# Tanh of a 4096×4096 matrix product plus a column bias

A Trainium2 kernel in Tile, and a series of changes to it. Each change is traced through the code, then its result is given.

Most of the output is computed as 61 items; an item takes one 256-row pair, or half of the contraction for two pairs, against a 1024-column block, and forms its 2×2 quadrants from the seven products `m1` to `m7`. A short opening computes the first three pairs of column block 0 with ordinary products. TensorE multiplies fp16 tiles into eight PSUM banks, `nc.vector` forms operand sums and combines results, `nc.scalar` copies and applies tanh, `nc.gpsimd` loads `b` and nearly all of `a`, and `nc.sync` stores most results and moves reused tiles through DRAM. Items start seven slots apart, with their products at offsets 0, 2, 4, 5, 6, 8 and 10, and `work` places most preparation steps in a slot. In column blocks 1 to 3 `twice` splits `m3` and `m4` of two neighbouring items once more, with `e6` and `e7` written over quarters of `d3` and `d4`; dependencies follow the order in which the code touches each tile, and each pool tag has a fixed number of slots.

## The reference

~~~python
import numpy as np
def setup_inputs():
    m, k, n = 4096, 4096, 4096
    return {
        "a": np.random.randn(m, k).astype(np.float32),
        "b": np.random.randn(k, n).astype(np.float32),
        "bias": np.random.randn(n).astype(np.float32),
    }
def reference(a: np.ndarray, b: np.ndarray, bias: np.ndarray) -> np.ndarray:
    return np.tanh(np.matmul(a, b) + bias)
import numpy as _np_drawn
_drawn = setup_inputs
def setup_inputs():
    _np_drawn.random.seed(43460892)
    return _drawn()
~~~

## The kernel

This version passes the check below.

~~~python
from contextlib import ExitStack
import concourse.bass as bass
import concourse.tile as tile
from concourse import mybir
from concourse._compat import with_exitstack
from concourse.bass import ds
P = 128
QP = 32
NB = 512
NCW = 2 * NB
T = 16
TB = 4
TP = T // 2
PLAIN = 3
WARM = 8
fp32 = mybir.dt.float32
fp16 = mybir.dt.float16
bf16 = mybir.dt.bfloat16
ADD = mybir.AluOpType.add
SUB = mybir.AluOpType.subtract
MUL = mybir.AluOpType.mult
TANH = mybir.ActivationFunctionType.Tanh
COPY = mybir.ActivationFunctionType.Copy
PRODUCTS = {
    0: ("m2", "s2", "b11"),
    2: ("m5", "s5", "b22"),
    4: ("m3", "a11", "d3"),
    5: ("m1", "s1", "d1"),
    6: ("m4", "a22", "d4"),
    8: ("m6", "s6", "e6"),
    10: ("m7", "s7", "e7"),
}
SLOTS = 7
LEAD = 3
FIRST = {0: 6, 2: 0, 4: 4, 5: 5, 6: 2, 8: 8, 10: 10}
LAST = (ds(0, 384), ds(384, 128))
TWICE = {1: ("m3", "m4"), 2: ("m3", "m4"), 3: ("m3", "m4")}
TWO = {"m3": ("a11", "d3", "c", 0), "m4": ("a22", "d4", "d", 1)}
PLACE = {
    "m3": {"s2": 0, "s5": 1, "s1": 2, "s6": 3, "s7": 0},
    "m4": {"s2": 1, "s5": 2, "s1": 0, "s6": 3, "s7": 1},
}
OVER = {"e6": (0, 1), "e7": (1, 0)}
HALF = (ds(0, NB // 2), ds(NB // 2, NB // 2))
QUADS = ("a11", "a12", "a21", "a22")
ORDER = "ABCCBAABCCBAABCCBAABCCBA"
ROWS = {"A": (0, 1), "B": (2, 3), "C": (4, 5)}
CTILES = (("e7_2", "e6_2"), ("e7_3", "e6_3"))
@with_exitstack
def kernel_body(
    ctx: ExitStack,
    tc: tile.TileContext,
    a: bass.AP,
    b: bass.AP,
    bias: bass.AP,
    out: bass.AP,
):
    nc = tc.nc
    M, K = a.shape
    K2, N = b.shape
    assert (M, K, K2, N) == (4096, 4096, 4096, 4096)
    NC = N // NCW
    NP = M // (2 * P)
    KQ = K // 4
    singles = ctx.enter_context(tc.tile_pool(name="singles", bufs=1))
    bops = ctx.enter_context(tc.tile_pool(name="bops", bufs=1))
    quads = ctx.enter_context(tc.tile_pool(name="quads", bufs=2))
    sums = ctx.enter_context(tc.tile_pool(name="sums", bufs=3))
    wide = ctx.enter_context(tc.tile_pool(name="wide", bufs=8))
    temps = ctx.enter_context(tc.tile_pool(name="temps", bufs=2))
    outs = ctx.enter_context(tc.tile_pool(name="outs", bufs=3))
    psum = ctx.enter_context(tc.tile_pool(name="psum", bufs=1, space=bass.MemoryType.PSUM))
    dram = ctx.enter_context(tc.tile_pool(name="dram", bufs=1, space=bass.MemoryType.DRAM))
    ctx.enter_context(tc.manual_schedule())
    def tt(out_, in0, in1, op):
        nc.vector.tensor_tensor(out=out_, in0=in0, in1=in1, op=op)
    zeros = singles.tile([P, NB], fp16, name="zeros")
    ident = singles.tile([P, P], fp16, name="ident")
    scratch = [dram.tile([P, 4, T, P], fp16, name=f"scratch_{i}") for i in range(NP)]
    def bank(n, s, what):
        two = items[n][2] is not None
        if what == "w":
            return banks[5 + 2 * (n % 2)]
        if what == "z":
            return banks[4 + 2 * (n % 2) + (s if two else 0)]
        return banks[(0 if what == "d" else 2) + (s if two else n % 2)]
    items = []
    for c in range(NC):
        order = list(range(NP)) if c % 2 == 0 else list(range(NP - 1, -1, -1))
        duo = tuple(order[:2])
        if c > 0:
            items += [(c, duo, 0, True), (c, duo, 1, True)]
        items += [(c, (i,), None, False) for i in order[2 if c else PLAIN:-2]]
        duo = tuple(reversed(order[-2:]))
        if c < NC - 1:
            items += [(c, duo, 0, False), (c, duo, 1, False)]
        else:
            items += [(c, (i,), None, False) for i in order[-2:]]
    early = {*range(5, NP)}
    partner, twos = {}, {}
    for c in TWICE:
        alone = [
            n for n, item in enumerate(items)
            if item[0] == c and item[2] is None and (c > 1 or item[1][0] in early)
        ]
        alone = alone[: len(alone) // 2 * 2]
        partner.update(zip(alone[::2], alone[1::2]))
        twos.update({n: [i for i in TWICE[c] if i == "m3" or n > alone[1]] for n in alone})
    second = {v: k for k, v in partner.items()}
    def by_two(n, what):
        return what in twos.get(n, ())
    def again(n):
        return items[n][3]
    def stays(n):
        return n + 2 < len(items) and items[n + 2][3]
    def natural(n):
        c, pairs, part, _ = items[n]
        return not again(n) and (c == 0 or (c == 1 and pairs[0] not in early))
    def kept(n):
        c, pairs, part, _ = items[n]
        return natural(n) and (c == 1 or pairs[0] in early)
    nat, aset = {}, {}
    def load_nat(n, r):
        c, pairs, part, _ = items[n]
        for u in range(2):
            if n < LEAD:
                tl = wide.tile([P, 4, KQ // 2], fp16, name="nat", tag="wide")
                for q in (0, 2, 1, 3):
                    src = a[ds((2 * pairs[0] + r) * P, P), ds(q * KQ + u * KQ // 2, KQ // 2)]
                    nc.gpsimd.dma_start(
                        out=tl[ds(q * QP, QP), :, :],
                        in_=src.rearrange("(mb p) k -> p mb k", p=QP),
                    )
            elif part is None:
                tl = wide.tile([P, 2, KQ], fp16, name="nat", tag="wide")
                for q in (0, 2, 1, 3):
                    src = a[ds((2 * pairs[0] + r) * P + u * 2 * QP, 2 * QP), ds(q * KQ, KQ)]
                    nc.gpsimd.dma_start(
                        out=tl[ds(q * QP, QP), :, :],
                        in_=src.rearrange("(mb p) k -> p mb k", p=QP),
                    )
            else:
                tl = wide.tile([P, 4, KQ // 2], fp16, name="nat", tag="wide")
                for q in (0, 2, 1, 3):
                    src = a[ds((2 * pairs[u] + r) * P, P), ds(q * KQ + part * KQ // 2, KQ // 2)]
                    nc.gpsimd.dma_start(
                        out=tl[ds(q * QP, QP), :, :],
                        in_=src.rearrange("(mb p) k -> p mb k", p=QP),
                    )
            nat[n, r, u] = tl
    def quad(n, name):
        if name not in aset[n]:
            aset[n][name] = quads.tile([P, T, P], fp16, name=name, tag=name)
        return aset[n][name]
    def transpose(dst, src, lowest):
        nb, tb = src.shape[2], src.shape[3] // QP
        split = [(0, nb, "P mb b (t x) -> P mb b t x")]
        if lowest:
            split = [(0, 1, "P mb b (x t) -> P mb b t x"), (1, nb - 1, split[0][2])]
        for b0, n, order in split:
            if n:
                nc.vector.transpose(
                    dst[:, ds(b0 * tb, n * tb), :].rearrange(
                        "P (b t) (mb p) -> P mb b t p", t=tb, p=QP
                    ),
                    src[:, :, ds(b0, n), :].rearrange(order, t=tb),
                )
    def turn(n, name, u):
        c, pairs, part, _ = items[n]
        r, h = int(name[1]) - 1, int(name[2]) - 1
        src = nat[n, r, u].rearrange("P mb (b h k) -> P mb b h k", h=2, k=TB * QP)[:, :, :, h, :]
        if part is None and n >= LEAD:
            dst = quad(n, name)[:, :, ds(u * 2 * QP, 2 * QP)]
        else:
            dst = quad(n, name)[:, ds(u * TP, TP), :]
        transpose(dst, src, h == 0 and not part and not (u and n < LEAD))
    def stored(n, name):
        c, pairs, part, _ = items[n]
        i = QUADS.index(name)
        if part is None:
            return [(quad(n, name), scratch[pairs[0]][:, i, :, :])]
        return [
            (quad(n, name)[:, ds(s * TP, TP), :], scratch[p][:, i, ds(part * TP, TP), :])
            for s, p in enumerate(pairs)
        ]
    def keep(n, name):
        if kept(n):
            for here, there in stored(n, name):
                nc.sync.dma_start(out=there, in_=here)
    def fetch(n, name):
        for here, there in stored(n, name):
            nc.sync.dma_start(out=here, in_=there)
    def asum(n, name, half=None):
        s = aset[n]
        x, y = {
            "s2": ("a21", "a22"), "s5": ("a12", "a11"), "s1": ("a22", "a11"),
            "s6": ("a21", "a11"), "s7": ("a22", "a12"),
        }[name]
        over = {"s6": "a21", "s7": "a12"}.get(name)
        if half == 1:
            pass
        elif over is None or stays(n):
            s[name] = sums.tile([P, T, P], fp16, name=name, tag="sum")
        else:
            s[name] = s[over]
        ts_ = ds(0, T) if half is None else ds(half * TP, TP)
        tt(s[name][:, ts_], s[x][:, ts_], s[y][:, ts_], SUB)
    bop, raw = {}, {}
    side = bops.tile([P, TB, NCW], fp16, name="side", tag="side")
    def new_bop(name, blk):
        if blk == 0 and name in ("b11", "e6"):
            bop[name, blk] = side[:, :, ds(0 if name == "b11" else NB, NB)]
        else:
            bop[name, blk] = bops.tile([P, TB, NB], fp16, name=f"{name}_{blk}", tag=f"{name}_{blk}")
        return bop[name, blk]
    def load_b(dst, c, blk, h, j, nt=TB):
        off = b.offset + (2 * blk + h) * TB * QP * N + c * NCW + j * NB
        dx, dt = (1, QP) if h or blk else (TB, 1)
        for t in range(0, TB, nt):
            for q in (0, 2, 1, 3):
                src = bass.AP(
                    tensor=b.tensor, offset=off + (q * KQ + t * dt) * N,
                    ap=[[dx * N, QP], [dt * N, nt], [1, NB]],
                )
                nc.gpsimd.dma_start(out=dst[ds(q * QP, QP), ds(t, nt)], in_=src)
    def load_raw(name, c, blk):
        raw[name, blk] = wide.tile([P, TB, NB], fp16, name=name, tag="wide")
        nt = TB // 2 if c == 2 and name == "b21" else TB
        load_b(raw[name, blk], c, blk, *((0, 1) if name == "b12" else (1, 0)), nt)
    def load_op(name, c, blk):
        load_b(new_bop(name, blk), c, blk, *((0, 0) if name == "b11" else (1, 1)))
    def bsum(name, blk):
        x, y, op = {
            "d3": ("b12", "b22", ADD), "d1": ("b11", "b22", SUB), "d4": ("b11", "b21", ADD),
            "e6": ("b11", "b12", ADD), "e7": ("b21", "b22", ADD),
        }[name]
        x, y = (bop[i, blk] if (i, blk) in bop else raw[i, blk] for i in (x, y))
        tt(new_bop(name, blk), x, y, op)
    bias_bc = singles.tile([P, NCW], fp32, name="bias_bc")
    def load_bias(c):
        nb = NB if c == NC - 1 else NCW
        for n0 in range(0, NCW, nb):
            src = bias[ds(c * NCW + n0, nb)]
            nc.sync.dma_start(
                out=bias_bc[:, ds(n0, nb)],
                in_=bass.AP(tensor=src.tensor, offset=src.offset, ap=[[0, P], *src.ap]),
            )
    def bias_parts():
        x = bops.tile([2 * QP, 2, NB], fp32, name="x", tag="d1_1")
        parts = bops.tile([2 * QP, 3, NB], bf16, name="parts", tag="d4_1")
        pick = bops.tile([2 * QP, 2, P], bf16, name="pick", tag="e6_1")
        nc.vector.memset(zeros, 0.0)
        nc.vector.memset(ident, 1.0)
        nc.vector.memset(x[:, 0], 0.0)
        nc.sync.dma_start(out=x[::QP, 0], in_=bias[:NCW].rearrange("(j n) -> j n", n=NB))
        nc.vector.memset(pick, 0.0)
        for j in range(2):
            nc.vector.memset(pick[ds(j * QP, 1), j], 1.0)
        return x, parts, pick
    def split_bias(i, x, parts, pick):
        if i == 0:
            nc.vector.tensor_scalar(
                out=parts[:, 0], in0=x[:, 0], scalar1=3e38, scalar2=-3e38,
                op0=mybir.AluOpType.min, op1=mybir.AluOpType.max,
            )
            tt(x[:, 1], x[:, 0], parts[:, 0], SUB)
        else:
            nc.vector.tensor_copy(parts[:, 1], x[:, 1])
            tt(parts[:, 2], x[:, 1], parts[:, 1], SUB)
    def spread_bias(x, parts, pick):
        ps = [psum.tile([P, NB], fp32, name="spread", tag=f"ps_{4 + j}") for j in range(2)]
        for i in range(3):
            for j in range(2):
                nc.tensor.matmul(ps[j], pick[:, j], parts[:, i], start=i == 0, stop=i == 2)
        for j in range(2):
            nc.scalar.copy(bias_bc[:, ds(j * NB, NB)], ps[j])
    state, asides = {}, {}
    def last_product(n, left, right):
        c, (pair,), part, _ = items[n]
        st = state[n, 0]
        for to, half, queue in ((st["v"], LAST[0], nc.sync), (st["w"], LAST[1], nc.scalar)):
            for t in range(T):
                nc.tensor.matmul(
                    to[:, half], aset[n][left][:, t, :], bop[right, t // TB][:, t % TB, half],
                    start=False, stop=t == T - 1, skip_group_check=True,
                )
            o = new_out()
            nc.scalar.activation(o[:, half], to[:, half], TANH)
            queue.dma_start(
                out=out[ds((2 * pair + 1) * P, P), ds(c * NCW + NB + half.start, half.size)],
                in_=o[:, half],
            )
    def product(n, what, left, right):
        c, pairs, part, _ = items[n]
        for s, pair in enumerate(pairs):
            st = state.setdefault((n, s), {})
            where = {"m2": "z", "m5": "z", "m1": "z", "m7": "z", "m3": "c", "m4": "d", "m6": "v"}[what]
            if n < LEAD:
                where = {"m1": "w", "m7": "w"}.get(what, where)
            st[where] = bank(n, s, where)
            ts_ = range(T) if part is None else range(TP)
            for i, t in enumerate(ts_):
                at = aset[n][left][:, t + s * TP, :]
                tb = t if part is None else part * TP + t
                bt = bop[right, tb // TB][:, tb % TB, :]
                nc.tensor.matmul(
                    st[where], at, bt,
                    start=(what == "m2" or n < LEAD and what == "m1") and i == 0, stop=i == len(ts_) - 1,
                    skip_group_check=True,
                )
            if n < LEAD:
                lead_after(n, what, st)
            else:
                after(n, s, what, st)
    def store(o, pair, r, c, j):
        nc.sync.dma_start(
            out=out[ds((2 * pair + r) * P, P), ds(c * NCW + j * NB, NB)], in_=o
        )
    def new_out():
        return outs.tile([P, NB], fp32, name="o", tag="o")
    def result(src, *where):
        o = new_out()
        nc.scalar.activation(o, src, TANH)
        store(o, *where)
    def after(n, s, what, st):
        c, pairs, part, _ = items[n]
        pair = pairs[s]
        first, last = part in (None, 0), part in (None, 1)
        if what == "m2":
            add21 = bias_bc[:, :NB] if first else asides[pair][0]
            add12 = bias_bc[:, NB:] if first else asides[pair][1]
            st["d"] = bank(n, s, "d")
            if by_two(n, "m4"):
                st["ds"] = temps.tile([P, NB], fp32, name="ds", tag="ds")
                tt(st["ds"], st["z"], add21, ADD)
            else:
                tt(st["d"], st["z"], add21, ADD)
            st["s"] = temps.tile([P, NB], fp32, name="s", tag="sc")
            tt(st["s"], st["z"], add12, SUB)
        elif what == "m5":
            st["c"] = bank(n, s, "c")
            if by_two(n, "m3"):
                tt(st["s"], st["z"], st["s"], SUB)
                if n in second:
                    twice_after(n, "m3")
            else:
                tt(st["c"], st["z"], st["s"], SUB)
        elif what == "m3":
            if last:
                st["cs"] = temps.tile([P, NB], fp32, name="cs", tag="sc")
                nc.scalar.copy(st["cs"], st["c"])
                if not first:
                    tt(st["cs"], st["cs"], asides[pair][2], ADD)
                result(st["c"], pair, 0, c, 1)
            else:
                asides[pair] = [
                    tl[:, i]
                    for tl in (wide.tile([P, 2, NB], fp32, name="aside", tag="wide") for _ in range(2))
                    for i in range(2)
                ]
                nc.scalar.copy(asides[pair][1], st["c"])
        elif what == "m1":
            if last:
                st["v"] = bank(n, s, "v")
                if n in partner:
                    twice(n, "m3", 2)
                if n < len(items) - 1:
                    tt(st["v"], st["cs"], st["z"], SUB)
                else:
                    st["w"] = bank(n - 1, s, "z")
                    for to, half in ((st["v"], LAST[0]), (st["w"], LAST[1])):
                        tt(to[:, half], st["cs"][:, half], st["z"][:, half], SUB)
            else:
                st["v"] = bank(n, s, "v")
                nc.scalar.activation(st["v"], st["z"], COPY, scale=-1.0)
        elif what == "m4":
            if last:
                st["ds"] = temps.tile([P, NB], fp32, name="ds", tag="ds")
                nc.scalar.copy(st["ds"], st["d"])
                if not first:
                    tt(st["ds"], st["ds"], asides[pair][3], ADD)
                result(st["d"], pair, 1, c, 0)
            else:
                nc.scalar.copy(asides[pair][0], st["d"])
        elif what == "m6":
            if last:
                result(st["v"], pair, 1, c, 1)
            else:
                nc.scalar.copy(asides[pair][2], st["v"])
        else:
            if last:
                if n in twos and n + 2 < len(items) and not again(n + 2) and not natural(n + 2):
                    fetch(n + 2, "a12")
                o = new_out()
                tt(o, st["ds"], st["z"], SUB)
                nc.scalar.activation(o, o, TANH)
                store(o, pair, 0, c, 0)
            else:
                nc.scalar.activation(asides[pair][3], st["z"], COPY, scale=-1.0)
    lefts, rights, away = [], {}, {}
    def new_right(what, *names):
        for name in names:
            rights[what, name] = wide.tile([P, TP, NB // 2], fp16, name="g", tag="wide")
    def new_lefts():
        lefts[:] = [
            tl[:, ds(i * TP, TP)]
            for tl in (wide.tile([P, T, P], fp16, name="h", tag="wide") for _ in range(2))
            for i in range(2)
        ]
    def quarter(what, r, j, i):
        return bop[TWO[what][1], 2 * r + i][:, :, HALF[j]]
    def twice_right(what, name):
        x, y, op = {
            "d1": ((0, 0), (1, 1), SUB), "d4": ((0, 0), (1, 0), ADD), "d3": ((0, 1), (1, 1), ADD),
            "e6": ((0, 0), (0, 1), ADD), "e7": ((1, 0), (1, 1), ADD),
        }[name]
        over = OVER.get(name)
        for i in range(2):
            if (what, name) in rights:
                to = rights[what, name][:, ds(i * TB, TB)]
            else:
                to = quarter(what, *over, i)
            tt(to, quarter(what, *x, i), quarter(what, *y, i), op)
    def move(what, c, out_):
        for name, (r, j) in OVER.items():
            if out_:
                away[what, c, name] = dram.tile([P, TP, NB // 2], fp16, name=f"away_{what}_{c}_{name}")
            for i in range(2):
                there = away[what, c, name][:, ds(i * TB, TB)]
                here = quarter(what, r, j, i)
                nc.sync.dma_start(*(there, here) if out_ else (here, there))
    def twice_left(n, what, name):
        left = TWO[what][0]
        p, q = ([aset[i][left][:, ds(h * TP, TP)] for h in range(2)] for i in (n, partner[n]))
        x, y = {
            "s2": (q[0], q[1]), "s5": (p[1], p[0]), "s1": (q[1], p[0]),
            "s6": (q[0], p[0]), "s7": (p[1], q[1]),
        }[name]
        tt(lefts[PLACE[what][name]], x, y, SUB)
    def twice_clear(n, what):
        where = TWO[what][2]
        for i, j in ((n, 1), (partner[n], 0)):
            nc.scalar.copy(bank(i, 0, where)[:, HALF[j]], zeros[:, HALF[0]])
    def twice(n, what, group):
        left_, right_, where, wh = TWO[what]
        p, q = bank(n, 0, where), bank(partner[n], 0, where)
        w = banks[5 + 2 * (n % 2)][:, HALF[wh]]
        def one(to, left, right):
            over = OVER.get(right, right)
            for t in range(TP):
                if isinstance(left, str):
                    at = lefts[PLACE[what][left]][:, t]
                else:
                    at = aset[left[0]][left_][:, left[1] * TP + t]
                if (what, right) in rights:
                    bt = rights[what, right][:, t]
                else:
                    bt = quarter(what, *over, t // TB)[:, t % TB]
                nc.tensor.matmul(
                    to, at, bt, start=False, stop=t == TP - 1, skip_group_check=True
                )
        if group == 0:
            one(q[:, HALF[0]], "s2", (0, 0))
            one(p[:, HALF[1]], "s5", (1, 1))
            x = new_out()[:, HALF[0]]
            nc.scalar.copy(x, q[:, HALF[0]])
            tt(w, x, p[:, HALF[1]], ADD)
        elif group == 1:
            one(w, "s1", "d1")
            one(q[:, HALF[0]], (partner[n], 1), "d4")
            one(p[:, HALF[1]], (n, 0), "d3")
            x = new_out()[:, HALF[0]]
            nc.scalar.copy(x, w)
            tt(p[:, HALF[0]], q[:, HALF[0]], x, SUB)
            tt(q[:, HALF[1]], p[:, HALF[1]], x, SUB)
        if group in (2, 3):
            one(p[:, HALF[0]], "s7", "e7")
        if group in (2, 4):
            one(q[:, HALF[1]], "s6", "e6")
        if group in (2, 3):
            twice_after(n, what)
        if group in (2, 4) and what == "m4":
            twice_after(partner[n], what)
    def twice_after(n, what):
        c, (pair,), part, _ = items[n]
        st = state[n, 0]
        if what == "m3":
            st["cs"] = temps.tile([P, NB], fp32, name="cs", tag="sc")
            tt(st["cs"], st["c"], st["s"], ADD)
            result(st["cs"], pair, 0, c, 1)
        else:
            tt(st["ds"], st["ds"], st["d"], ADD)
            result(st["ds"], pair, 1, c, 0)
    def lead_bias(n):
        nc.scalar.copy(bank(n, 0, "d"), bias_bc[:, :NB])
    def set_aside(st):
        st["zs"] = temps.tile([P, NB], fp32, name="zs", tag="sc")
        nc.scalar.copy(st["zs"], st["z"])
    def lead_add(n):
        c, (pair,), part, _ = items[n]
        st = state[n, 0]
        if n == 0:
            set_aside(st)
        tt(st["d"], st["d"], st["zs"], ADD)
        st["ds"] = temps.tile([P, NB], fp32, name="ds", tag="ds")
        nc.scalar.copy(st["ds"], st["d"])
    def lead_after(n, what, st):
        c, (pair,), part, _ = items[n]
        if what == "m2":
            st["c"] = bank(n, 0, "c")
            tt(st["c"], bias_bc[:, NB:], st["z"], SUB)
            if n:
                set_aside(st)
        elif what == "m3":
            st["cs"] = temps.tile([P, NB], fp32, name="cs", tag="sc")
            nc.scalar.copy(st["cs"], st["c"])
            result(st["d"], pair, 1, c, 0)
        elif what == "m1":
            st["v"] = st["c"]
            tt(st["v"], st["cs"], st["w"], SUB)
        elif what == "m5":
            o = new_out()
            tt(o, st["cs"], st["z"], ADD)
            nc.scalar.activation(o, o, TANH)
            store(o, pair, 0, c, 1)
            tt(st["ds"], st["ds"], st["z"], SUB)
        elif what == "m6":
            result(st["v"], pair, 1, c, 1)
        elif what == "m7":
            o = new_out()
            tt(o, st["ds"], st["w"], SUB)
            nc.scalar.activation(o, o, TANH)
            store(o, pair, 0, c, 0)
    work = {}
    def at_slot(slot, f, *args):
        work.setdefault(slot, []).append((f, args))
    def prepare(n):
        s0 = SLOTS * (n - 1)
        part = items[n][2]
        if again(n):
            at_slot(s0, lambda: aset[n].update((i, aset[n - 2][i]) for i in QUADS))
        elif natural(n):
            loads = {0: (-5, -4), 1: (4, 5), 2: (6, 7)}.get(n, (s0 - 7, s0 - 4))
            for r in (1, 0):
                at_slot(loads[1 - r], load_nat, n, r)
                if n == 1 and r:
                    at_slot(loads[0], store_ends, "A")
            turns = {
                0: (("a22", (-2, -1)), ("a21", (-2, -1)), ("a11", (3, 3)), ("a12", (3, 4))),
                1: (("a22", (5, 6)), ("a21", (5, 6)), ("a11", (8, 9)), ("a12", (8, 9))),
                2: (("a22", (10, 10)), ("a21", (12, 12)), ("a11", (14, 14)), ("a12", (15, 15))),
                3: (("a22", (15, 15)), ("a21", (17, 17)), ("a11", (18, 18)), ("a12", (19, 19))),
            }.get(n, [(i, (s0 + x, s0 + y)) for i, (x, y) in {
                "a22": (0, 0), "a21": (2, 2), "a11": (3, 4), "a12": (5, 5)
            }.items()])
            for name, at in turns:
                at_slot(at[0], turn, n, name, 0)
            for name, at in turns:
                at_slot(at[1], turn, n, name, 1)
                if n == 0 and name == "a22":
                    at_slot(-1, asum, n, "s2", 0)
                if n:
                    at_slot(at[1], keep, n, name)
        else:
            behind = n - 2 in partner
            for name, at in (
                ("a22", 1 if behind and by_two(n - 2, "m4") else 0), ("a21", 1),
                ("a11", -1 if n in second else 0 if behind else 2), ("a12", 4),
            ):
                if name != "a12" or n - 2 not in twos:
                    at_slot(s0 + at, fetch, n, name)
        late = stays(n)
        end_ = n == len(items) - 1
        sums_at = {"s2": 4, "s5": 6, "s1": 9}
        sums_at["s6"] = 12 if late else 13 if end_ else 8
        sums_at["s7"] = 15 if late else 12 if end_ else 13
        if n == 0:
            at_slot(-1, asum, n, "s2", 1)
            sums_at = {"s1": 10, "s5": 11, "s6": 12, "s7": 13}
        elif n == 1:
            sums_at = {"s2": 6, "s1": 9, "s5": 9, "s6": 13, "s7": 15}
        elif n == 2:
            sums_at = {"s2": 6, "s1": 8, "s5": 9, "s6": 12, "s7": 13}
        elif n == 3:
            sums_at["s2"] = 3
        elif n - 2 in partner and by_two(n - 2, "m4"):
            sums_at["s2"] = 3
        if n - 2 in twos and n not in twos and part is None:
            sums_at["s5"] = 8
        for name, at in sums_at.items():
            at_slot(s0 + at, asum, n, name)
        if n < LEAD:
            at_slot(s0 + 11, lead_add, n)
            if n:
                at_slot(s0 + 4, lead_bias, n)
    def change(c, part, n):
        s0 = SLOTS * n
        blks = (2 * part, 2 * part + 1)
        for i, blk in enumerate(blks):
            at_slot(s0 + 1, load_op, "b11", c, blk)
            at_slot(s0 + 3, load_op, "b22", c, blk)
            at_slot(s0 + (4 if part else -3), load_raw, "b12", c, blk)
            at_slot(s0 + (8 if part else -2), load_raw, "b21", c, blk)
            s1 = s0 + 2 * part + i
            at_slot(s1 + 8, bsum, "d3", blk)
            at_slot(s1 + 9, bsum, "e6", blk)
            at_slot(s1 + 11, bsum, "d1", blk)
            at_slot(s1 + 12, bsum, "d4", blk)
            at_slot(s1 + 13, bsum, "e7", blk)
    mb = {}
    def opening_b(i, *js):
        for j in js or (0, 1):
            name = f"b{i % 2 + 1}{j + 1}"
            if i % 2 == j:
                load_op(name, 0, i // 2)
            else:
                load_raw(name, 0, i // 2)
    def right(kt, j):
        i, t = divmod(kt, TB)
        name = f"b{i % 2 + 1}{j + 1}"
        return (bop if i % 2 == j else raw)[name, i // 2][:, t, :]
    def down(m, j, k0, k1, fresh=False, stop=False):
        for kt in range(k0, k1):
            nc.tensor.matmul(
                mb[m % 4, j], aq[m, kt // T][:, kt % T, :], right(kt, j),
                start=fresh and kt == k0, stop=stop and kt == k1 - 1, skip_group_check=True,
            )
    aq = {}
    for h in range(2):
        for m in range(4):
            aq[m, h] = quads.tile([P, T, P], fp16, name=f"o{QUADS[m]}", tag=QUADS[m])
        for m in ROWS["C"]:
            aq[m, h] = bops.tile([P, T, P], fp16, name="ao", tag=CTILES[h][m - 4])
    rest = [(temps, "sc"), (temps, "ds"), (outs, "o"), (temps, "sc"), (temps, "ds"), (outs, "o"), (outs, "o")]
    taken = [0]
    def narrow(name):
        pool, tag = rest[taken[0] % len(rest)]
        taken[0] += 1
        return pool.tile([P, NB], fp32, name=name, tag=tag)
    spill = {}
    def put_aside(m, j):
        spill[m, j] = narrow("spill")
        nc.scalar.copy(spill[m, j], mb[m % 4, j])
    def bring_back(m, j):
        nc.scalar.copy(mb[m % 4, j], spill.pop((m, j)))
    def add_bias(m, aside):
        for j in range(2):
            to = spill[m, j] if aside else mb[m, j]
            tt(to, to, bias_bc[:, ds(j * NB, NB)], ADD)
    landed = {}
    def land(key, m, k0, nk, nrow=2):
        tl = sums.tile([P, 4 * nrow, nk * QP], fp16, name="land", tag="sum")
        for q in (0, 2, 1, 3):
            src = a[ds(m * P, nrow * P), ds(q * KQ + k0 * QP, nk * QP)]
            nc.gpsimd.dma_start(
                out=tl[ds(q * QP, QP)], in_=src.rearrange("(mb p) k -> p mb k", p=QP)
            )
        landed[key] = (tl, m, k0, nk)
    def turn_in(key, rows, k0=None, nk=None):
        tl, m0, l0, ln = landed[key]
        k0, nk = (l0, ln) if k0 is None else (k0, nk)
        for m in rows:
            src = tl[:, ds(4 * (m - m0), 4), ds((k0 - l0) * QP, nk * QP)]
            transpose(
                aq[m, k0 // T][:, ds(k0 % T, nk), :],
                src.rearrange("P mb (b k) -> P mb b k", k=min(nk, TB) * QP), k0 == 0,
            )
    def fill(n, w):
        ps = psum.tile([P, NB], fp32, name="warm", tag="ps_3")
        for i in range(n):
            nc.tensor.matmul(
                ps[:, ds(0, w)], zeros[:, :P], zeros[:, :w], start=i == 0, stop=i == n - 1
            )
    first = sums.tile([P, 4, 4, TB * QP], fp16, name="first", tag="sum")
    coarse = [bops.tile([P, 4, TB * QP], fp32, name="coarse", tag=t) for t in ("d3_1", "d3_2")]
    def load_first(m, queue, out_):
        src = a[ds(m * P, P), :].rearrange("p (q k) -> p q k", q=4)[:, :, ds(0, TB * QP)]
        queue.dma_start(out=out_, in_=src)
    load_first(0, nc.sync, coarse[0])
    load_first(1, nc.scalar, coarse[1])
    bias_tiles = bias_parts()
    fill(WARM, NB)
    load_first(2, nc.gpsimd, first[:, 2])
    nc.gpsimd.affine_select(
        out=ident, in_=ident, compare_op=mybir.AluOpType.is_equal, fill=0.0,
        base=0, pattern=[[-1, P]], channel_multiplier=1,
    )
    load_first(3, nc.gpsimd, first[:, 3])
    new_bop("b11", 0)
    raw["b12", 0] = side[:, :, ds(NB, NB)]
    for t in range(0, TB, 2):
        for q in (0, 2, 1, 3):
            src = bass.AP(
                tensor=b.tensor, offset=b.offset + (q * KQ + t) * N,
                ap=[[TB * N, QP], [N, 2], [1, NCW]],
            )
            nc.gpsimd.dma_start(out=side[ds(q * QP, QP), ds(t, 2), :], in_=src)
    land("C0", 4, 0, TP)
    opening_b(1)
    land("B1", 2, TB, TP)
    def turn_first(m, copy):
        if m < 2:
            copy(first[:, m], coarse[m])
        if m == 0:
            split_bias(0, *bias_tiles)
        tp = psum.tile([P, TB, P], fp16, name="tp", tag=f"ps_{4 + m}")
        for t in range(TB):
            nc.tensor.transpose(tp[:, t, :], first[:, m, :].rearrange("P q (x t) -> P t (q x)", t=TB)[:, t], ident)
        for t in range(0, TB, 2):
            copy(aq[m, 0][:, ds(t, 2), :], tp[:, ds(t, 2), :])
    turn_first(0, nc.vector.tensor_copy)
    fill(1, NB)
    turn_first(1, nc.scalar.copy)
    fill(3, NB)
    split_bias(1, *bias_tiles)
    turn_first(2, nc.vector.tensor_copy)
    fill(1, NB)
    turn_first(3, nc.scalar.copy)
    spread_bias(*bias_tiles)
    fill(2, NB)
    land("A1", 0, TB, TP)
    opening_b(2)
    for m in range(4):
        for j in range(2):
            mb[m, j] = psum.tile([P, NB], fp32, name=f"ps_{2 * m + j}", tag=f"ps_{2 * m + j}")
    banks = [mb[i] for i in ((3, 0), (0, 0), (2, 1), (1, 0), (2, 0), (0, 1), (3, 1), (1, 1))]
    ends = {}
    def end(m, j):
        if m in ROWS["C"]:
            if m not in ends:
                ends[m] = wide.tile([P, 2, NB], fp32, name="ends", tag="wide")
            o = ends[m][:, j]
        else:
            ends[m, j] = o = narrow("o") if m in ROWS["B"] or (m, j) == (0, 1) else new_out()
        nc.scalar.activation(o, mb[m % 4, j], TANH)
    def store_ends(g):
        for j in range(2):
            for m in reversed(ROWS[g]):
                nc.gpsimd.dma_start(
                    out=out[ds(m * P, P), ds(j * NB, NB)],
                    in_=ends[m][:, j] if g == "C" else ends[m, j],
                )
    def visit(v):
        g = ORDER[v]
        i = ORDER[:v].count(g)
        rows = ROWS[g]
        across = [(m, j) for j in range(2) for m in rows]
        if v == 0:
            for m in range(4):
                for j in range(2):
                    down(m, j, 0, 2, True)
        if i == 0 and g in "AB":
            for m, j in across:
                down(m, j, 2, TB, stop=True)
                if g == "A":
                    put_aside(m, j)
            return
        leaves = g != "B" and g != ORDER[v + 1]
        if i == 7:
            across = [(m, j) for j in range(2) for m in reversed(rows)]
        for m, j in across if v > 4 else [(m, j) for m in rows for j in range(2)]:
            down(m, j, TB * i, TB * (i + 1), i == 0, leaves or i == 7)
            if i == 7:
                end(m, j)
                if (m, j) == (3, 0):
                    lead_bias(0)
                if g == "B":
                    bring_back(*next(iter(spill)))
            elif leaves:
                put_aside(m, j)
            other = m + 4 if g == "A" else m - 4
            if leaves and i < 7 and (other, j) in spill:
                bring_back(other, j)
    def last_visit(j):
        for m in ROWS["A"]:
            down(m, j, 7 * TB, 8 * TB, stop=True)
            end(m, j)
    for slot, f, *args in (
        (-22, turn_in, "C0", (4, 5)),
        (-21, add_bias, 2, False), (-21, add_bias, 3, False),
        (-20, add_bias, 0, True), (-20, add_bias, 1, True),
        (-20, land, "C2", 4, TP, TP), (-20, opening_b, 3),
        (-19, turn_in, "B1", (2,), TB, 2), (-19, turn_in, "B1", (2,), TB + 2, 2),
        (-19, turn_in, "B1", (3,), TB, TB),
        (-18, turn_in, "A1", (0,), TB, 2), (-18, turn_in, "A1", (0,), TB + 2, 2),
        (-18, turn_in, "A1", (1,), TB, TB), (-18, turn_in, "A1", (0, 1), TP, TB),
        (-17, turn_in, "B1", (2, 3), TP, TB),
        (-17, land, "B3", 2, 3 * TB, TP), (-17, land, "A3", 0, 3 * TB, TP), (-17, opening_b, 4),
        (-17, add_bias, 4, True), (-17, add_bias, 5, True), (-17, bsum, "d4", 0),
        (-16, turn_in, "C2", (4, 5)),
        (-15, land, "C4", 4, T, TP), (-15, opening_b, 5),
        (-15, bsum, "d3", 0), (-15, bsum, "e6", 0), (-14, bsum, "d1", 0), (-14, bsum, "e7", 0),
        (-13, turn_in, "B3", (2, 3), 3 * TB, TB), (-13, turn_in, "B3", (2, 3), T, TB),
        (-13, turn_in, "A3", (0, 1), 3 * TB, TB), (-13, turn_in, "A3", (0, 1), T, TB),
        (-12, land, "B5", 2, 5 * TB, TP), (-12, land, "A5", 0, 5 * TB, TP), (-12, opening_b, 6),
        (-12, bsum, "d4", 1), (-12, bsum, "d3", 1), (-11, bsum, "e6", 1), (-11, bsum, "d1", 1),
        (-10, turn_in, "C4", (4, 5)), (-10, bsum, "e7", 1),
        (-9, land, "C6", 4, 6 * TB, TP), (-9, opening_b, 7),
        (-9, bsum, "d4", 2), (-8, bsum, "d3", 2), (-8, bsum, "e6", 2),
        (-7, turn_in, "B5", (2, 3)), (-7, turn_in, "A5", (0, 1)),
        (-6, land, "AB7", 0, 7 * TB, TB, 4),
        (-6, bsum, "d1", 2), (-6, bsum, "e7", 2),
        (-4, turn_in, "C6", (4, 5)),
        (-3, bsum, "d4", 3), (-3, bsum, "d3", 3), (-3, bsum, "d1", 3),
        (-2, turn_in, "AB7", (2, 3)),
        (0, turn_in, "AB7", (0, 1)), (0, bsum, "e6", 3), (1, bsum, "e7", 3),
        (0, store_ends, "B"), (7, store_ends, "C"),
    ):
        at_slot(slot, f, *args)
    for n in range(len(items)):
        aset[n] = {}
        prepare(n)
    for c in range(1, NC):
        n = next(n for n in range(len(items)) if items[n][0] == c)
        change(c, 0, n - 2)
        change(c, 1, n - 1)
        at_slot(SLOTS * (n - 1) + 3, load_bias, c)
    for c in TWICE:
        s0 = SLOTS * next(n for n in range(len(items)) if items[n][0] == c)
        at_slot(s0 + 10, rights.clear)
        at_slot(s0 + 10, new_right, "m3", "d1", "d4", "d3")
        for i, name in enumerate(("d1", "d4", "d3", "e6", "e7")):
            at_slot(s0 + 10 + i, twice_right, "m3", name)
        at_slot(s0 + 10, new_right, "m4", "d1")
        at_slot(s0 + 14, new_right, "m4", "d4", "d3")
        for at, name in ((15, "d1"), (16, "d4"), (17, "d3"), (28, "e6"), (29, "e7")):
            at_slot(s0 + at, twice_right, "m4", name)
        at_slot(s0 + 14, new_lefts)
        if c < NC - 1:
            s1 = SLOTS * max(n for n in partner if items[n][0] == c)
            for what, there, back in (("m3", 6, 6), ("m4", 10, 14)):
                at_slot(s0 + there, move, what, c, True)
                at_slot(s1 + back, move, what, c, False)
    groups = {}
    for n in partner:
        s0 = SLOTS * n
        for name, at in (("s2", 1), ("s5", 1), ("s1", 2), ("s6", 3), ("s7", 4)):
            at_slot(s0 + at, twice_left, n, "m3", name)
        at_slot(s0 + 2, twice_clear, n, "m3")
        groups[s0 + 2] = (n, "m3", 0)
        groups[s0 + 4] = (n, "m3", 1)
        if by_two(n, "m4"):
            for name, at in (("s2", 4), ("s5", 5), ("s1", 6), ("s6", 6), ("s7", 7)):
                at_slot(s0 + at, twice_left, n, "m4", name)
            at_slot(s0 + 5, twice_clear, n, "m4")
            groups[s0 + 6] = (n, "m4", 0)
            groups[s0 + 7] = (n, "m4", 1)
            if partner[n] == len(items) - 1:
                groups[s0 + 8] = (n, "m4", 3)
                groups[s0 + 13] = (n, "m4", 4)
            else:
                groups[s0 + 8] = (n, "m4", 2)
    for slot in range(1 - len(ORDER), SLOTS * len(items) + 4):
        for f, args in work.get(slot, ()):
            f(*args)
        if slot < 0:
            visit(slot + len(ORDER) - 1)
        elif slot == 3:
            last_visit(0)
            last_visit(1)
        for pos, p in PRODUCTS.items():
            n, r = divmod(slot - pos, SLOTS)
            if r == 0 and 0 <= n < len(items):
                if n < LEAD:
                    product(n, *PRODUCTS[FIRST[pos]])
                elif p[0] in ("m3", "m4") and by_two(n, p[0]):
                    pass
                elif n < len(items) - 1 or p[0] not in ("m6", "m7"):
                    product(n, *p)
                elif p[0] == "m6":
                    product(n, *PRODUCTS[10])
                else:
                    last_product(n, *PRODUCTS[8][1:])
        if slot in groups:
            twice(*groups[slot])
_INS = ['a', 'b', 'bias']
_OUTS = [((4096, 4096), 'float32')]
def kernel(**inputs):
    import numpy as _np
    import concourse.bacc as _bacc
    import concourse.tile as _tile
    from concourse import mybir as _mybir
    from concourse.bass_utils import run_bass_kernel_spmd as _run
    nc = _bacc.Bacc("TRN2", target_bir_lowering=False, num_devices=1)
    arrays, args = {}, []
    for name in _INS:
        a = _np.ascontiguousarray(inputs[name])
        if a.dtype.kind in "iu":
            a = a.astype(_np.int64)
        arrays[f"in_{name}_dram"] = a
        args.append(nc.dram_tensor(f"in_{name}_dram", a.shape, _mybir.dt.from_np(a.dtype), kind="ExternalInput").ap())
    for i, (shape, dtype) in enumerate(_OUTS):
        dt = _mybir.dt.from_np(_np.dtype(dtype))
        args.append(nc.dram_tensor(f"out_{i}_dram", shape, dt, kind="ExternalOutput").ap())
    with _tile.TileContext(nc) as tc:
        kernel_body(tc, *args)
    r = _run(nc, [arrays], core_ids=[0])
    got = tuple(r.results[0][f"out_{i}_dram"] for i in range(len(_OUTS)))
    return got[0]
~~~

## The check

Each version is built for the chip and then run in the instruction-level simulator with its race detector on. The run must end, and the outputs must be finite and agree with the reference within bounds. A version can fail by a data race (a PSUM bank conflict among them), a semaphore race, a deadlock, NaN or inf, wrong values, a read of memory that it has not written, or a refusal by the build. The simulator fills memory that was never written with NaN and refuses most reads of bytes that still belong to an earlier tile. Tile gives a tile its slot at its first write; tiles of one tag take their slots in the order in which the code first writes them, while other ready work may be reordered; a deadlock over slots is found when the kernel is built.

## Change 1, to the kernel above

~~~diff
--- before.py
+++ after.py
@@ -828,7 +828,7 @@
         at_slot(s0 + 14, new_lefts)
         if c < NC - 1:
             s1 = SLOTS * max(n for n in partner if items[n][0] == c)
-            for what, there, back in (("m3", 6, 6), ("m4", 10, 14)):
+            for what, there, back in (("m3", 6, 13 if c == 1 else 6), ("m4", 10, 14)):
                 at_slot(s0 + there, move, what, c, True)
                 at_slot(s1 + back, move, what, c, False)
     groups = {}
~~~

For `c == 1` the change issues the reload of the `m3` quarters, `move("m3", c, False)`, at slot `s1 + 13` in place of `s1 + 6`. Two things are to be checked: whether the reloaded `d3` quarters are written before the first full-width `m3` product after the last pair reads them, and whether every `twice` read of `e6` and `e7` in those quarters precedes the reload.

The last pair of `c == 1` begins at item 21, so `s1` is 147 and the four `nc.sync` reloads are issued in slot 160. Item 22 skips its own `m3` through `by_two`. The next plain `m3` belongs to item 23, in slot 7·23 + 4 = 165, and reads all 512 columns of `bop["d3", 0]` to `bop["d3", 3]`. The reload is traced first on those tiles, so the matmuls wait for its semaphores; the Trainium skill ("DMA: Bandwidth & Descriptors") states that the full count means the data has landed. With `out_` false, `move` creates no tile, so no slot wait is added.

`twice` reads `e6` and `e7` only in groups 2 to 4, and for `m3` the only such call is `twice(n, "m3", 2)` in the `m1` branch of `after`. For items 15, 17, 19 and 21 it runs in slots 110, 124, 138 and 152. Groups 0 and 1 read quarters `(0, 0)` and `(1, 1)` and the `rights` tiles. Every read is traced before slot 160, so the reload waits for all of them.

Verdict: it passes the check.

Result: the version passed the check.

## Change 2, on top of change 1

~~~diff
--- before.py
+++ after.py
@@ -105,7 +105,7 @@
         ]
         alone = alone[: len(alone) // 2 * 2]
         partner.update(zip(alone[::2], alone[1::2]))
-        twos.update({n: [i for i in TWICE[c] if i == "m3" or n > alone[1]] for n in alone})
+        twos.update((n, TWICE[c]) for n in alone)
     second = {v: k for k, v in partner.items()}
     def by_two(n, what):
         return what in twos.get(n, ())
@@ -420,7 +420,10 @@
                 to = rights[what, name][:, ds(i * TB, TB)]
             else:
                 to = quarter(what, *over, i)
-            tt(to, quarter(what, *x, i), quarter(what, *y, i), op)
+            engine = nc.vector
+            engine.tensor_tensor(
+                out=to, in0=quarter(what, *x, i), in1=quarter(what, *y, i), op=op
+            )
     def move(what, c, out_):
         for name, (r, j) in OVER.items():
             if out_:
@@ -823,7 +826,7 @@
             at_slot(s0 + 10 + i, twice_right, "m3", name)
         at_slot(s0 + 10, new_right, "m4", "d1")
         at_slot(s0 + 14, new_right, "m4", "d4", "d3")
-        for at, name in ((15, "d1"), (16, "d4"), (17, "d3"), (28, "e6"), (29, "e7")):
+        for at, name in ((15, "d1"), (16, "d4"), (17, "d3"), (18, "e6"), (19, "e7")):
             at_slot(s0 + at, twice_right, "m4", name)
         at_slot(s0 + 14, new_lefts)
         if c < NC - 1:
~~~

The change sends `m4` of each column block's first pair through `twice` as well, and builds the `m4` operands `e6` and `e7` ten slots earlier. Two things are to be checked: whether every plain `m4` product that needs `d4` precedes the overwrite of its quarters, and whether the first pair's `ds` tile can get a `temps` slot without waiting on a later instruction of the same queue.

In `c == 1`, `s0` is 91. The full-width `m4` products of items 13 and 14 fall in slots 97 and 104, and items 15 and 16 now take `pass` through `by_two`. `e6` and `e7` overwrite their quarters of `d4` in slots 109 and 110, and the reload in slot 161 precedes item 23's `m4` in slot 167. Every plain product finds `d4` intact.

Item 14 covers two pairs, so its `m4` in slot 104 takes two `ds` tiles, all that `bufs=2` allows. Both are last read by `tt(o, st["ds"], st["z"], SUB)` in `m7`, slot 108. Item 15's `m2` comes in slot 105, where `tt(st["ds"], st["z"], add21, ADD)` now needs a third tile.

That instruction waits for a slot which only the slot 108 subtraction frees, and the subtraction stands behind it on `nc.vector`, where `tc.manual_schedule()` keeps the instructions in the order in which the code wrote them. TensorE is held too: item 15's `m5`, slot 107, must not change the `z` bank before the blocked read, and item 14's `m7` is behind it. The circle is closed.

Verdict: it deadlocks.

Result: the version deadlocked.

~~~text
DeadlockException: Deadlock detected!
Tile ds_3768 (needed by I-3769, InstTensorTensor from kernel.py::76) is waiting for a slot of tag 'ds' (without tag= or offset=, a tile's tag is its name) of pool 'temps' (bufs=2); all of that tag's slots are held by ds_3724, ds_3738.
If the tiles on a line above must be live at the same time, raise bufs= for their tag or give some of them another tag.
  line 898, in kernel: with _tile.TileContext(nc) as tc:
~~~

## Change 3, on top of change 1

~~~diff
--- before.py
+++ after.py
@@ -97,7 +97,7 @@
         else:
             items += [(c, (i,), None, False) for i in order[-2:]]
     early = {*range(5, NP)}
-    partner, twos = {}, {}
+    partner, twos, opens = {}, {}, []
     for c in TWICE:
         alone = [
             n for n, item in enumerate(items)
@@ -105,7 +105,8 @@
         ]
         alone = alone[: len(alone) // 2 * 2]
         partner.update(zip(alone[::2], alone[1::2]))
-        twos.update({n: [i for i in TWICE[c] if i == "m3" or n > alone[1]] for n in alone})
+        twos.update((n, TWICE[c]) for n in alone)
+        opens.append(alone[0])
     second = {v: k for k, v in partner.items()}
     def by_two(n, what):
         return what in twos.get(n, ())
@@ -330,7 +331,7 @@
             add21 = bias_bc[:, :NB] if first else asides[pair][0]
             add12 = bias_bc[:, NB:] if first else asides[pair][1]
             st["d"] = bank(n, s, "d")
-            if by_two(n, "m4"):
+            if by_two(n, "m4") and n not in opens:
                 st["ds"] = temps.tile([P, NB], fp32, name="ds", tag="ds")
                 tt(st["ds"], st["z"], add21, ADD)
             else:
@@ -420,7 +421,10 @@
                 to = rights[what, name][:, ds(i * TB, TB)]
             else:
                 to = quarter(what, *over, i)
-            tt(to, quarter(what, *x, i), quarter(what, *y, i), op)
+            engine = nc.vector
+            engine.tensor_tensor(
+                out=to, in0=quarter(what, *x, i), in1=quarter(what, *y, i), op=op
+            )
     def move(what, c, out_):
         for name, (r, j) in OVER.items():
             if out_:
@@ -491,6 +495,10 @@
         else:
             tt(st["ds"], st["ds"], st["d"], ADD)
             result(st["ds"], pair, 1, c, 0)
+    def late_sum(n):
+        st = state[n, 0]
+        st["ds"] = temps.tile([P, NB], fp32, name="ds", tag="ds")
+        nc.scalar.copy(st["ds"], st["d"])
     def lead_bias(n):
         nc.scalar.copy(bank(n, 0, "d"), bias_bc[:, :NB])
     def set_aside(st):
@@ -823,7 +831,7 @@
             at_slot(s0 + 10 + i, twice_right, "m3", name)
         at_slot(s0 + 10, new_right, "m4", "d1")
         at_slot(s0 + 14, new_right, "m4", "d4", "d3")
-        for at, name in ((15, "d1"), (16, "d4"), (17, "d3"), (28, "e6"), (29, "e7")):
+        for at, name in ((15, "d1"), (16, "d4"), (17, "d3"), (18, "e6"), (19, "e7")):
             at_slot(s0 + at, twice_right, "m4", name)
         at_slot(s0 + 14, new_lefts)
         if c < NC - 1:
@@ -839,6 +847,8 @@
         at_slot(s0 + 2, twice_clear, n, "m3")
         groups[s0 + 2] = (n, "m3", 0)
         groups[s0 + 4] = (n, "m3", 1)
+        if n in opens:
+            at_slot(s0 + 4, late_sum, n)
         if by_two(n, "m4"):
             for name, at in (("s2", 4), ("s5", 5), ("s1", 6), ("s6", 6), ("s7", 7)):
                 at_slot(s0 + at, twice_left, n, "m4", name)
~~~

The change gives the first pair's `m4` to `twice`, builds `e6` and `e7` earlier, and fills the opening item's `ds` from `st["d"]` in `late_sum`. Two things are to be checked: whether `late_sum` reads bank `d` before `twice_clear` and the `m4` groups overwrite it, and whether both earlier `ds` tiles have their last reads issued before `late_sum` first writes its own.

The opening item of `c == 1` is 15. Being in `opens`, it runs `tt(st["d"], st["z"], add21, ADD)` in slot 105, into `banks[1]`. Item 14's `m6` and `m7` in slots 106 and 108 use banks 2 to 5, item 15's `m5` uses 6, and the `m3` part of `twice` uses 2, 3 and 7, so the sum stays in place. `late_sum` copies it in slot 109. `twice_clear(15, "m4")` follows in slot 110 and the `m4` groups in slots 111 to 113, so each overwrite is traced after the copy and waits for it.

Item 14 takes two `ds` tiles in slot 104, and its `m7` reads both for the last time in slot 108. `late_sum` first writes its tile in slot 109, so it waits only for subtractions issued earlier. Item 16 takes the other slot in slot 112. Item 17 asks in slot 119, after item 15's last read in slot 115. In `c == 2` and `c == 3` the same two steps, the `m7` reads and `late_sum`, again stand 17 and 18 slots after the block's first item starts, so two slots suffice.

Verdict: it passes the check.

Result: the version passed the check.

## Change 4, on top of change 1

~~~diff
--- before.py
+++ after.py
@@ -420,7 +420,10 @@
                 to = rights[what, name][:, ds(i * TB, TB)]
             else:
                 to = quarter(what, *over, i)
-            tt(to, quarter(what, *x, i), quarter(what, *y, i), op)
+            engine = nc.gpsimd if what == "m4" else nc.vector
+            engine.tensor_tensor(
+                out=to, in0=quarter(what, *x, i), in1=quarter(what, *y, i), op=op
+            )
     def move(what, c, out_):
         for name, (r, j) in OVER.items():
             if out_:
@@ -823,7 +826,7 @@
             at_slot(s0 + 10 + i, twice_right, "m3", name)
         at_slot(s0 + 10, new_right, "m4", "d1")
         at_slot(s0 + 14, new_right, "m4", "d4", "d3")
-        for at, name in ((15, "d1"), (16, "d4"), (17, "d3"), (28, "e6"), (29, "e7")):
+        for at, name in ((15, "d1"), (16, "d4"), (17, "d3"), (18, "e6"), (19, "e7")):
             at_slot(s0 + at, twice_right, "m4", name)
         at_slot(s0 + 14, new_lefts)
         if c < NC - 1:
~~~

The change runs the `m4` calls of `twice_right` on `nc.gpsimd` and builds `e6` and `e7` at `s0 + 18` and `s0 + 19`. Two things are to be checked: whether the `nc.gpsimd` sums can wait for their `wide` slots without blocking a load those slots depend on, and whether every product that reads `d4` at full width finds its quarters intact.

In `c == 2`, `s0` is 203. The last load into a `wide` tile before the sums is `load_raw("b21", ...)` in slot 204, and the first `nc.gpsimd` sum is in slot 218. The raw tiles are last read by `e7` in slot 212 and the `aside` tiles in slot 216, all on `nc.vector`. Three `m3` rights, three `m4` rights and two `lefts` then make exactly 8. The loads needed are ahead of the sums on the queue, and the next `load_raw` is in slot 298. No load is blocked.

`twos` gives items 31 and 32 only `m3`, since `n > alone[1]` is false for both. Their `m4` remains a plain `product` in slots 223 and 230, reading all 512 columns of `bop["d4", 0]` to `bop["d4", 3]`. Yet `e6` replaces quarter `(0, 1)` with `(0, 0) + (0, 1)` in slot 221, and `e7` replaces `(1, 0)` with `(1, 0) + (1, 1)` in slot 222. The reload comes only in slot 301.

Item 31 is pair 2. Its false `m4` passes through `st["d"]` and `st["ds"]` into rows 512–767, columns 2048–2559, which come out wrong.

Verdict: it gives wrong values.

Result: the version gave wrong values.

~~~text
output 0 (4096, 4096): relative error 1.903e-01 (under 2e-2 is asked for); farthest at (512, 2051): -1.0 for 1.0
~~~

## Change 5, on top of change 3

~~~diff
--- before.py
+++ after.py
@@ -421,7 +421,7 @@
                 to = rights[what, name][:, ds(i * TB, TB)]
             else:
                 to = quarter(what, *over, i)
-            engine = nc.vector
+            engine = nc.gpsimd if what == "m4" else nc.vector
             engine.tensor_tensor(
                 out=to, in0=quarter(what, *x, i), in1=quarter(what, *y, i), op=op
             )
~~~

The change moves the `m4` calls of `twice_right` from `nc.vector` to `nc.gpsimd`, leaving their slots as they were. Two things are to be checked: whether the `nc.gpsimd` queue, which also issues the loads, can reach these sums without a circular wait over `wide` slots, and whether `e6` and `e7` overwrite the `d4` quarters only after `move` and the sums for `d4` and `d3` read them.

In `c == 1`, `s0` is 91. The last load ahead of the sums on `nc.gpsimd` is `load_raw("b21", ...)` in slot 92, and the sums stand in slots 106 to 110. The four raw tiles in `wide` are last read by `e7` in slot 100 and the four `aside` tiles by slot 104, all on `nc.vector`. Three `m3` rights remain; three `m4` rights and two `lefts` fill the 8 slots. For its slot a sum therefore waits only for vector work traced earlier, whose loads already precede it. The next load, `load_nat` in slot 154, finds the `m3` rights last read in slot 151. No circle arises.

`move("m4", c, True)` reads quarters `(0, 1)` and `(1, 0)` in slot 101. The `d4` sum reads `(1, 0)` in slot 107 and the `d3` sum reads `(0, 1)` in slot 108. `e6` writes `(0, 1)` in slot 109 and `e7` writes `(1, 0)` in slot 110, each waiting for those reads. The Trainium skill ("GPSIMD Engine Reference") gives each core its own 16 partitions in every instruction, so these elementwise sums never cross cores.

Verdict: it passes the check.

Result: the version passed the check.
